# A change to a kernel

A Trainium2 kernel in Tile. Each change is traced through the code before it is run; then its result is given, and at the end why.

## The inputs

From the reference program:

~~~python
D_MODEL = 1024
BATCH = 1
SEQ = 2048
DEPTH = 1
DEC_BATCH = 1
DEC_SEQ = 64
PAST_LEN = 512
CHUNK = 64
D_PLE = 256
D_A = 1024
CONV_W = 3
H_B = 8
K_B = 128
V_B = 128
D_B = H_B * V_B
SPLIT_SIZES = (D_A, D_A, D_A, D_A, H_B * K_B, H_B * K_B, D_B, D_B, D_MODEL, D_MODEL)
N_IN = 4 * D_A + 2 * H_B * K_B + 2 * D_B + 2 * D_MODEL
EPS = 1e-6
QK_SCALE = K_B ** -0.5
kernel_name = 'hybrid_shortconv_hgrn2_stream_step'
_drawn_inputs = setup_inputs
def setup_inputs(seed: int = 0) -> dict:
    key = jax.random.key(seed)
    ks = jax.random.split(key, 20)
    nrm = jax.random.normal
    f32 = jnp.float32
    return {
        'x_prompt': nrm(ks[0], (BATCH, SEQ, D_MODEL), f32),
        'x_sample': nrm(ks[1], (DEC_BATCH, DEC_SEQ, D_MODEL), f32),
        'state_conv': nrm(ks[2], (DEPTH, DEC_BATCH, CONV_W - 1, D_A), f32),
        'state_hgrn': 0.5 * nrm(ks[3], (DEPTH, DEC_BATCH, H_B, K_B, V_B), f32),
        'p_prompt': nrm(ks[4], (DEPTH, BATCH, SEQ, D_PLE), f32),
        'p_sample': nrm(ks[5], (DEPTH, DEC_BATCH, DEC_SEQ, D_PLE), f32),
        'w_in': nrm(ks[6], (DEPTH, D_MODEL, N_IN), f32) * D_MODEL ** -0.5,
        'conv_w': nrm(ks[7], (DEPTH, CONV_W, D_A), f32) * CONV_W ** -0.5,
        'lb_raw': 0.1 * nrm(ks[8], (DEPTH + 1, H_B * K_B), f32),
        'g_pre': 1.0 + 0.05 * nrm(ks[9], (DEPTH, D_MODEL), f32),
        'g_onorm': 1.0 + 0.05 * nrm(ks[10], (DEPTH, D_B), f32),
        'w_a_out': nrm(ks[11], (DEPTH, D_A, D_MODEL), f32) * D_A ** -0.5,
        'w_b_out': nrm(ks[12], (DEPTH, D_B, D_MODEL), f32) * D_B ** -0.5,
        'w_o': nrm(ks[13], (DEPTH, D_MODEL, D_MODEL), f32) * D_MODEL ** -0.5,
        'g_post': 1.0 + 0.05 * nrm(ks[14], (DEPTH, D_MODEL), f32),
        'g_ple': 1.0 + 0.05 * nrm(ks[15], (DEPTH, D_MODEL), f32),
        'w_ple_gate': nrm(ks[16], (DEPTH, D_MODEL, D_MODEL), f32) * D_MODEL ** -0.5,
        'w_ple_proj': nrm(ks[17], (DEPTH, D_PLE, D_MODEL), f32) * D_PLE ** -0.5,
    }
def setup_inputs(seed=0):
    import zlib
    import numpy as np
    out = dict(_drawn_inputs(seed))
    spreads = {}
    factors = {'g_ple': 8.0}
    for name, (base, spread) in spreads.items():
        noise = np.random.default_rng([zlib.crc32(name.encode()), seed]).standard_normal(out[name].shape)
        drawn = base * np.exp(spread * noise) if base else spread * noise
        out[name] = __import__('jax').numpy.asarray(drawn.astype(out[name].dtype))
    for name, factor in factors.items():
        out[name] = (out[name] * factor).astype(out[name].dtype)
    return out
~~~

## The kernel

This version passes the check below. Parts that the changes do not touch are left out, as marked.

~~~python
# ... lines 1 to 4 stand in the diff
import concourse.tile as tile
from concourse import mybir
from concourse.masks import make_identity
from concourse._compat import with_exitstack
F32 = mybir.dt.float32
F32R = mybir.dt.float32r
I32 = mybir.dt.int32
AF = mybir.ActivationFunctionType
ALU = mybir.AluOpType
PSUM = bass.MemoryType.PSUM
DRAM = bass.MemoryType.DRAM
P = 128
D = 1024
KB = D // P
KH = KB // 2
NH = 8
CH = 64
SEQ = 2048
DEC = 64
TOK = SEQ + DEC
PLE = 256
EPS = 1e-6
# ... lines 27 to 45 stand in the diff
                    groups.append(dict(off=o, len=min(2 * CH, b - o), sample=sample, first=t0 + o == 0, end=o + 2 * CH >= b))
# ... lines 47 to 54 stand in the diff
    ("c", "S3", "T3", True, False),
    ("d", "S1", "T1", True, False),
    ("b", "S2", "T2", True, True),
    ("a", "A12", "B21", False, True),
    ("c", "A22", "T4", False, True),
# ... lines 60 to 79 left out
):
    nc = tc.nc
    V, A, G, T, SP = nc.vector, nc.scalar, nc.gpsimd, nc.tensor, nc.sync
    blocks = plan()
    NPART = max(len(b["parts"]) for b in blocks)
    const = ctx.enter_context(tc.tile_pool(name="const", bufs=1))
    wp = ctx.enter_context(tc.tile_pool(name="wp", bufs=4))
    ring = ctx.enter_context(tc.tile_pool(name="ring", bufs=RING))
    small = ctx.enter_context(tc.tile_pool(name="small", bufs=4))
    dram = ctx.enter_context(tc.tile_pool(name="dram", bufs=1, space=DRAM))
    psg = ctx.enter_context(tc.tile_pool(name="psg", bufs=5, space=PSUM))
    psa = ctx.enter_context(tc.tile_pool(name="psa", bufs=3, space=PSUM))
    uid = [0]
# ... lines 93 to 109 stand in the diff
    V.memset(mhalf, -0.5)
    vec = const.tile([P, 9, KB], F32, tag="vec", name="vec")
# ... lines 112 to 120 stand in the diff
    lb0, lb1 = vec[:, 7, :], vec[:, 8, :]
    hist_p = const.tile([P, KB, 2], F32, tag="histp", name="hist_p")
    V.memset(hist_p, 0.0)
    hist_s = const.tile([P, KB, 2], F32, tag="hists", name="hist_s")
    states = [None] * NH
    lone = [const.tile([P, 1, P], F32, tag=f"lone{i}", name=f"lone{i}") for i in range(3)]
    def constants():
        tri = rt(P)
        G.memset(tri, 1.0)
# ... lines 130 to 146 left out
        V.tensor_tensor(tmp, lb, omlb, ALU.add)
        V.reciprocal(tmp, tmp)
        V.tensor_tensor(lb, lb, tmp, ALU.mult)
        V.tensor_scalar(omlb, lb, -1.0, 1.0, ALU.mult, ALU.add)
        V.tensor_scalar(nomlb, lb, 1.0, -1.0, ALU.mult, ALU.add)
# ... lines 152 to 158 stand in the diff
        raw = wp.tile([P, 4, P], F32, tag="raw", name=nm("raw"), bufs=5)
        SP.dma_start(raw, src)
        return raw
    lows, turn = {}, [0]
    def low_tile():
# ... lines 164 to 166 left out
        return wp.tile([P, 4, P], F32R, tag="lo", name=nm("lo"))
    def sum_tile(dt=F32):
        return wp.tile([P, 4, P], dt, tag="s", name=nm("s"), bufs=3)
    def split_w(raw, key=None, queue=SP):
        hi = wp.tile([P, 4, P], F32R, tag="hi", name=nm("hi"))
# ... lines 172 to 176 left out
        lo = wp.tile([P, 4, P], F32R, tag="lo", name=nm("lo"))
# ... lines 178 to 182 left out
    def load_w(idx, anew=False):
        parts = []
        for half_ in range(2):
            raw = load_raw(w_blk[idx, half_])
# ... lines 187 to 190 left out
    last, hooks, copies, adds = [None], [], [None], [None]
# ... lines 192 to 207 left out
    def run(gen, n=None):
        for i, _ in enumerate(gen):
# ... lines 210 to 221 left out
    def combined(i1, i2, first):
        queue = SP if first else G
# ... lines 224 to 240 left out
    def prepare_sums(firsts, ahead):
        groups = [(idx + g, idx + KH + g) for idx in firsts for g in range(KH)]
# ... lines 243 to 249 left out
        def keep(name, i1, s):
# ... lines 251 to 256 left out
        nxt = load(*groups[0])
        yield
        for n, (i1, _) in enumerate(groups):
            a11, a21, a22, a12 = nxt
            if ahead and n + 1 < len(groups):
                nxt = load(*groups[n + 1])
# ... lines 263 to 270 left out
            if not ahead and n + 1 < len(groups):
                nxt = load(*groups[n + 1])
            yield
    def sgroup(i1, i2, hc, sink, first, mid=None, by_k=False):
        w = combined(i1, i2, first)
        ps, got = {}, {}
        def product(n, ks):
            bank, block, operand, start, _ = PRODUCTS[n]
# ... lines 279 to 281 left out
            for k in ks:
                xhi, xlo = hc[operand][k]
                add = partial(T.matmul, ps[bank], skip_group_check=not start)
# ... lines 285 to 291 left out
        for n, (bank, _, _, _, stop) in enumerate(PRODUCTS):
# ... lines 293 to 301 left out
            if n == 3:
                u2 = got[0]
                adds[0] = V.tensor_tensor(u2, u2, ps["b"], ALU.add).ins
            elif n == 4:
                sink(0, 0, ps["a"], None)
            elif n == 5:
                sink(1, 0, u2, ps["c"])
                adds[0] = V.tensor_tensor(got[1], got[1], got[2], ALU.add).ins
                sink(1, 1, u2, got[1])
            elif n == 6:
# ... lines 312 to 318 stand in the diff
        t = hf()
        V.tensor_tensor(t, x, y, ALU.add)
        return t
    def into(dst, x, y):
        if y is None:
            A.copy(dst, x)
        else:
            V.tensor_tensor(dst, x, y, ALU.add)
    def plain_group(i1, i2, hs, sink, raws=None, between=None):
        w, ps = {}, {}
        def split_of(c, h):
            key = ((i1, i2)[c], h)
            raw = raws[c, h] if raws else load_raw(w_blk[key])
# ... lines 332 to 336 left out
        def add(c, ks):
# ... lines 338 to 373 left out
        return narrow(dict(B11=b11, B21=b21, T3=b12, T4=b21, T1=b11, B22=b22)[name])
    def in_turn(stages, operand):
        todo = [(st, n) for st in stages for n in range(7)]
# ... lines 377 to 381 left out
        for i, (st, n) in enumerate(todo):
            if n == 0:
                st["mid"], st["bank"] = [], {}
            xs = made.pop(i)
            for g in range(KH):
# ... lines 387 to 393 left out
                add = partial(T.matmul, ps, skip_group_check=not start)
# ... lines 395 to 424 left out
    def mm3(ps, w, act, k, c, ks=range(KB)):
        hi, lo = w[k // 4]
# ... lines 427 to 429 left out
        last[0] = T.matmul(ps, lo[:, k % 4, :], xhi[:, c], start=False, stop=k == ks[-1]).ins
    def cols_of(s):
        return slice(s["off"], s["off"] + s["n"])
    def gemm(idx, act, segs, anew=False):
# ... lines 434 to 453 left out
    def gemm_by_k(idxs, act, segs, anew=False):
# ... lines 455 to 463 left out
    def gemms(idx0, act, segs, by_k=False, late=KB - 1):
# ... lines 465 to 474 left out
    def tiles_of(n):
        return [(i, min(i * P, n - P)) for i in range((n + P - 1) // P)]
    def rstd_of(ms_ap, out_ap, scale, start=0):
        scaled = V.tensor_scalar(out_ap, ms_ap, scale, EPS, ALU.mult, ALU.add).ins
        shape = [out_ap.shape[0], out_ap.shape[1]]
        G.tensor_tensor(out_ap, out_ap, mhalf[start : start + shape[0], :].to_broadcast(shape), ALU.pow)
        return scaled
    def cols_tile(n):
        return small.tile([P, (n + P - 1) // P], F32, tag=f"cols{n}", name=nm("cols"))
    def spread(cols, n):
        pb = ps_attn()
        with placed():
            for i, o in tiles_of(n):
                T.transpose(pb[:, o : o + P], cols[:, i : i + 1].to_broadcast([P, P]), ident)
        return pb[:, :n]
# ... lines 490 to 496 stand in the diff
        cols = cols_tile(n)
        with placed():
            for i, o in tiles_of(n):
                T.transpose(pc[:, i * P : i * P + P], acc[:, o : o + P], ident)
        nt = cols.shape[1]
        V.tensor_reduce(cols, cols3(pc, nt), axis=mybir.AxisListType.X, op=ALU.add)
        rstd_of(cols, cols, 1.0 / D)
        return cols
    def rms(acc, out, segs, copy=A.copy):
        cols = [col_rstd(acc[:, cols_of(sg)], sg["n"]) for sg in segs]
        yield
        for sg, col in zip(segs, cols):
            copy(out[:, cols_of(sg)], spread(col, sg["n"]))
        yield
    def sum_squares(j, src, acc, n):
        if j == 0:
            A.activation(acc, src, AF.Square)
        else:
            sq = rt(n)
            A.activation(sq, src, AF.Square)
# ... lines 517 to 527 stand in the diff
            for cols, o, i in todo[n : n + 2]:
                xts = [rt(512), rt(512)]
                for q, xt in enumerate(xts):
                    G.dma_start(xt, x_tok[o : o + P, q * 512 : q * 512 + 512])
                nxt.append((cols, i, xts))
            for cols, i, xts in now:
                sc = small.tile([P, 2], F32, tag="ss2", name=nm("ss2"))
                with behind_all(copies):
                    for q, xt in enumerate(xts):
                        A.activation(xt, xt, AF.Square, accum_out=sc[:, q : q + 1])
                V.tensor_tensor(sc[:, 0:1], sc[:, 0:1], sc[:, 1:2], ALU.add)
                rstd_of(sc[:, 0:1], cols[:, i : i + 1], 1.0 / D)
            yield
# ... lines 541 to 551 left out
        hi, lo = split_rt(s)
        hc["T3"].append((half(hi, 1), half(lo, 1)))
        hc["T1"].append((half(hi, 0), half(lo, 0)))
        hi, lo = rt(dt=F32R), rt(dt=F32R)
# ... lines 556 to 561 left out
    def operands(hc, rs, load):
        for i in range(KH):
            pair = []
            for k in (i, i + KH):
                pair.append(load(k))
                scaled_x(pair[-1], k, rs)
            hc["B11"].append(narrow(half(pair[0], 0)))
            sums_of(hc, pair)
            hi, lo = split_rt(pair[1])
            hc["B21"].append((half(hi, 0), half(lo, 0)))
            hc["B22"].append((half(hi, 1), half(lo, 1)))
            yield
    summed = []
    def first_operands(hc, rs, xs, hs):
        ends, added = [], []
        for k in range(KB):
            with behind_all(ends[k - 2][1:] if k >= 2 else ()):
                scaled_x(xs[k], k, rs)
            if k < KH:
                tiles = [rt(dt=F32R) for _ in range(2)]
# ... lines 582 to 610 left out
    def keep_gates(kept, kind, j, outs):
        for q, t in enumerate(outs):
            kept[kind, j + q] = spill(f"g{kind}_", j + q)
            G.dma_start(kept[kind, j + q], t)
    def gates(bl, hc, kept, first):
        groups = [(kind, j) for kind in (GA, GB) for j in range(0, KB, 2)]
        for kind, j in groups[: -1 if first else None]:
            outs = [rt(), rt()]
            sgroup(kind * 8 + j, kind * 8 + j + 1, hc, gate_sink(outs), first, by_k=(kind, j) == groups[0] and not first)
            keep_gates(kept, kind, j, outs)
            yield
# ... lines 622 to 640 stand in the diff
                    into(half(ct, h), x, y)
                    if h == 0:
                        times_u(0, left["v"])
                elif h == 0:
                    left["v"] = x
                else:
                    times_u(1, whole(x, y))
            sgroup(VA * 8 + j, CA * 8 + j, hc, sink_u, first)
# ... lines 649 to 656 stand in the diff
                if c == 1:
                    into(half(b, h), x, y)
                else:
                    A.activation(half(z, h), whole(x, y), AF.Silu)
            if j == KB - 1 and ready is not None:
                ready()
            sgroup(ZA * 8 + j, BA * 8 + j, hc, sink_z, first)
            V.tensor_tensor(conv, conv, b, ALU.mult)
            V.tensor_tensor(conv, conv, z, ALU.mult)
            a.append(split_rt(conv) if first else conv)
    def chunks(t):
# ... lines 668 to 674 stand in the diff
                A.activation(half(sf, h), whole(x, y), AF.Sigmoid)
            else:
                into(half(qe, h), x, y)
        if hs and hd == 0:
            plain_group(FF * 8, QQ * 8, hs, sink_f)
        else:
            sgroup(FF * 8 + hd, QQ * 8 + hd, hc, sink_f, first)
        lg, b, eq = rt(), rt(), rt()
        A.activation(lg, sf, AF.Ln, bias=lb[:, hd : hd + 1], scale=omlb[:, hd : hd + 1])
        A.activation(sf, sf, AF.Identity, bias=omlb[:, hd : hd + 1], scale=nomlb[:, hd : hd + 1])
# ... lines 685 to 693 stand in the diff
                A.activation(eq, lg, AF.Exp)
                exps = A.activation(lg, lg, AF.Exp, scale=-1.0).ins
            with tc.issue_after(exps):
                A.activation(qe, qe, AF.Silu)
            V.tensor_tensor(f[:, 1:nch], r[:, 1:nch], chunks(eq)[:, : nch - 1, CH - 1], ALU.mult)
            V.tensor_copy(f[:, 0:1], r[:, 0:1])
            for g in bl["groups"]:
                if g["sample"]:
                    c = g["off"] // CH
# ... lines 703 to 718 stand in the diff
        def sink_v(c, h, x, y):
            if c == 1:
                into(half(vt, h), x, y)
            else:
                A.activation(half(z, h), whole(x, y), AF.Silu)
        sgroup(ZB * 8 + hd, IV * 8 + hd, hc, sink_v, first, mid=scaled)
        return dict(eq=eq, f=f, ka=ka, kb=kb, qe=qe, qx=qx, vt=vt, z=z, last=bl["last"], carry=None)
    def cols3(t, nt):
        return t[:, : nt * P].rearrange("p (g c) -> p g c", c=P)
    def head_attn(ip, gs, d, hd):
        nt, ln = len(gs), gs[0]["len"]
        o0, n = gs[0]["off"], nt * ln
        qe, z, att = d["qe"], d["z"], atts[ip]
        single = ln < P
        assert nt == 1 or not single
        rows = slice(P - ln, P)
        def tile3(i=None):
            if single and i is not None:
                return lone[i]
            if nt == 1:
                return small.tile([P, 1, P], F32, tag="one", name=nm("one"), bufs=5)
            return cols3(rt(nt * P), nt)
        def cols(t, g):
            end = g["off"] + ln
            return t[:, end - P : end]
        def firsts(t, o, n):
            return t[:, o : o + n * P].rearrange("p (g c t) -> p g c t", c=2, t=CH)[:, :, 0, :]
        p_k, p_v = ps_attn(), ps_attn()
        with placed():
            for i, g in enumerate(gs):
                T.transpose(p_k[:, i * P : i * P + P], cols(d["kb"], g), ident)
            for i, g in enumerate(gs):
                T.transpose(p_v[:, i * P : i * P + P], cols(d["vt"], g), ident)
# ... lines 752 to 761 stand in the diff
        with placed():
            for i, g in enumerate(gs):
                o = g["off"]
                if not single and i % 2 == 0:
                    m = min(2, nt - i)
                    T.matmul(firsts(p_a, i * P, m), d["ka"][:, o // 2 : o // 2 + P], firsts(qe, o, m), start=True, stop=True)
                T.matmul(p_a[:, i * P + CH : i * P + P], cols(d["kb"], g), qe[:, o + ln - CH : o + ln], start=True, stop=True)
        pa3 = cols3(p_a, nt)
# ... lines 770 to 776 stand in the diff
        yield
        p_u = ps_attn()
        with placed():
            for i in range(nt):
# ... lines 781 to 785 left out
            cur = small.tile([P, P], F32, tag="s0", name=nm("s0"), bufs=1)
# ... lines 787 to 818 left out
        on = tile3(2)
# ... lines 820 to 833 left out
    def path_b(bl, hc, first, kept, fills, hs):
# ... lines 835 to 837 left out
        for hd in range(NH):
            d = head_prep(bl, hc, hd, first, hs)
            if not (first and hd == 0):
                next(fills, None)
            assert not hooks
            attn = [head_attn(i, gs, d, hd) for i, gs in enumerate(bl["parts"])]
            hooks.extend([None] * 3 if first and hd == 0 else [])
            for step in range(4):
                hooks.extend(partial(next, g) for g in attn)
                if step == 2:
# ... lines 848 to 856 stand in the diff
            if held is not None:
                hi, lo = held[j]
            else:
                raw = wp.tile([P, 4, P], F32, tag="raw", name=nm("raw"), bufs=5)[:, :2, :]
                SP.dma_start(raw, w_ple[j])
                with tc.high_priority():
                    hi = wp.tile([P, 4, P], F32R, tag="hi", name=nm("hi"))[:, :2, :]
                    lo = low_tile()[:, :2, :]
                    A.copy(hi, raw)
# ... lines 866 to 872 stand in the diff
                    last[0] = T.matmul(pp, lo[:, k, :], xhi[:, c], start=False, stop=k == 1).ins
                with tc.high_priority():
                    if shared and j < 4 and s is bl["segs"][1]:
                        V.tensor_copy(t[:, c], pp)
                    else:
                        copied = copies[0] = A.copy(t[:, c], pp).ins
            if bl["last"]:
                kept["p", j] = t
            else:
                kept["p", j] = spill("p", j)
                G.dma_start(kept["p", j], t)
                if not shared:
                    lows["p", j] = dram.tile([P, 2, P], F32, tag=f"lop{j}", name=nm("low"), bufs=1)
                    SP.dma_start(lows["p", j], lo.bitcast(F32))
            with behind_all((copied,) if hooks else ()):
                hook()
            yield
    def reload(d, pace=False):
        t = rt()
        dma = G.dma_start(t, d)
        if pace:
            paced(dma)
        return t
    def merge(bl, a, kept, extra):
        segs = bl["segs"]
        ob, m, mg, loaded = [], [], [], {}
        def fetch(kind, j):
            if j < KB:
                loaded[kind, j] = reload(kept[kind, j])
# ... lines 902 to 925 left out
    def merge_in_turn(a, kept, mg, made):
# ... lines 927 to 936 left out
        def loads(idx, n):
            kind, tiles = {
# ... lines 939 to 945 left out
            if kind is not None:
                tiles.extend(reload(kept[kind, j], n >= 0) for j in range(len(tiles), len(tiles) + KH))
        return [
            dict(idx=W_A, raw=a, sink=sink_a, anew=("A11", "A12")),
            dict(idx=W_B, raw=ob, sink=sink_b, anew=("A11", "A12")),
        ], loads
    def final_out(segs, mg, xo, acc, late):
        for j, pss in enumerate(gemms(W_O, mg, segs, True, late)):
            xo.append(rt())
# ... lines 955 to 964 stand in the diff
        begun = set()
# ... lines 966 to 990 stand in the diff
            for i in (j - 1,) if 0 < j < KB - 1 else (j - 1, j) if j else ():
                sum_squares(i, xo[i][:, c], acc2[:, c], n)
            yield
        yield from rms(acc2, rs2, segs, copy)
        for j in range(KB):
            xj = xo[j][:, c]
            if kept is not None:
                kept["x", j] = spill("x", j)
                G.dma_start(kept["x", j], xo[j])
            if len(h2) <= j:
                h2.append(rt() if raw else (rt(dt=F32R), rt(dt=F32R)))
            t = h2[j] if raw else rt()
            V.scalar_tensor_tensor(t[:, c], xj, g_ple[:, j : j + 1], rs2[:, c], ALU.mult, ALU.mult)
            if not raw:
                split(t[:, c], h2[j][0][:, c], h2[j][1][:, c])
            elif kept is not None:
                kept["h2", j] = spill("h2", j)
                G.dma_start(kept["h2", j], t)
                h2[j] = None
            yield
    def final_gate(bl, segs, h2, kept, queue=G):
        def fetch(j):
            return [reload(kept[kind, j]) for kind in "xp"] if j < KB else None
        nxt = fetch(0)
        for j in range(KB):
            pss = gemm(W_G + j, h2, segs)
            (xj, pj), nxt = nxt, fetch(j + 1)
            t = rt()
            for s, ps in zip(segs, pss):
# ... lines 1020 to 1026 stand in the diff
            for j in range(len(h2), len(h2) + KH):
                hi, lo = rt(dt=F32R), rt(dt=F32R)
                paced(G.dma_start(lo.bitcast(F32), kept["h2", j]))
                h2.append((hi, lo))
            yield
            for hi, lo in h2[-KH:]:
                split(lo.bitcast(F32), hi, lo)
            yield
    def gate_in_turn(bl, h2, xo, kept):
        def sink(g, c, h, x, y):
            j = g + c * KH
            v = whole(x, y)
            gate = hf() if y is None else v
# ... lines 1040 to 1047 stand in the diff
            with behind_all(m for m in copies + adds if m is not None):
                for gen, n in todo:
                    run(gen, n)
        for counts in zip_longest(*(plan for _, plan in plans), fillvalue=0):
            todo = [(gen, n) for (gen, _), n in zip(plans, counts) if n]
            hooks.append(partial(steps, todo) if todo else None)
    kepts = [{} for _ in blocks]
    A.dma_start(vec, vecs)
    A.dma_start(hist_s, hist0)
    with tc.high_priority():
        ph0 = load_p(blocks[0], SP)
        raws = [rt(4 * P).rearrange("p (j k c) -> p j k c", j=2, c=P) for _ in range(KH)]
        raws = [raw[:, j] for raw in raws for j in range(2)]
        xs, w1 = [], {}
        def ask_ple(*js):
            for j in js:
                SP.dma_start(raws[j], w_ple[j])
# ... lines 1065 to 1071 stand in the diff
        ask_ple(0, 1)
        ask_x(2)
        ask_ple(2, 3)
        ask_x(2)
        ask_ple(4, 5)
# ... lines 1077 to 1079 left out
        ph1 = load_p(blocks[1], SP)
        ask_w(0)
        ask_w(1)
        held = []
        def held_split(j):
            both = rt(4 * P, F32R).rearrange("p (h k c) -> p h k c", h=2, c=P)
# ... lines 1086 to 1092 stand in the diff
            done = [held_split(j) for j in range(2)][-1]
    first_ple = ple(blocks[0], ph, kepts[0], held, True)
    acc, rs = rt(), rt()
    def add_square(k):
        sq = rt() if k else acc
        ends = [A.activation(sq, xs[k], AF.Square).ins]
        if k:
            ends.append(V.tensor_tensor(acc, acc, sq, ALU.add).ins)
        return ends
    for n, ks in enumerate(((0,), (1, 2), (3, 4), (5,), (6,), (7,))):
        with behind_all(done):
            for k in ks:
                done = add_square(k)
        with placed():
            run(first_ple, 1)
# ... lines 1108 to 1124 stand in the diff
        run(ops, 1)
        with placed():
            run(second_ple, 1)
    outs = [rt(), rt()]
    with behind_all(done):
        plain_group(GB * 8 + KB - 2, GB * 8 + KB - 1, hs, gate_sink(outs), w1, next_k)
    keep_gates(kepts[0], GB, KB - 2, outs)
    run(second_ple)
    run(ops)
    constants()
    fills = gates(blocks[0], hc, kepts[0], True)
# ... lines 1136 to 1147 stand in the diff
                if 1 <= j <= 4:
                    next(rows, None)
                if j >= 3:
                    next(sums_, None)
                yield
        def ready():
            a_first.extend(narrow(half(t, 0)) for t in a[:KH])
        path_a(bl, hc, a, first, side(rows, iter(()) if first else sums_ahead), None if first else ready)
# ... lines 1156 to 1158 left out
        mg, xo, h2, acc = [], [], [], rt()
        if first:
            mg = merge(bl, a, kept, sums_ahead)
        else:
            parts = [None] * KB
            def made(j, h):
                if nxt:
                    if parts[j] is None:
                        parts[j] = rt(dt=F32R), rt(dt=F32R)
                    split(half(mg[j], h), *(half(t, h) for t in parts[j]))
            stages, loads = merge_in_turn(a, kept, mg, made)
# ... lines 1170 to 1194 stand in the diff
            if first:
                run(final_gate(bl, segs, h2, kept))
# ... lines 1197 to 1203 stand in the diff
            assert not hooks
            first_rows = [narrow(half(t, 0)) for t in h2[:KH]]
            run(in_turn([gate_in_turn(bl, h2, xo, kept)], first_rows))
    G.dma_start(conv_p, hist_p)
    G.dma_start(conv_s, hist_s)
def kernel(**inputs):
    import numpy as np
    import concourse.bacc as bacc
# ... lines 1212 to 1222 left out
    rows = [i[k][0] for k in ("g_pre", "g_onorm", "g_post", "g_ple")] + list(i["conv_w"][0]) + list(i["lb_raw"])
    vecs = np.stack(rows).reshape(9, KB, P).transpose(2, 0, 1)
    arrays = dict(
        x_tok=x,
        x_fm=x.T,
        p_fm=p.T,
# ... lines 1229 to 1232 left out
        s0=i["state_hgrn"][0, 0],
# ... lines 1234 to 1243 left out
    conv = [np.ascontiguousarray(r[k].transpose(2, 1, 0)).reshape(1, 1, 2, D) for k in ("conv_p", "conv_s")]
    st = [r[k].reshape(1, 1, NH, P, P) for k in ("hgrn_p", "hgrn_s")]
    xp = np.concatenate([y[:CUT], y[CUT + DEC :]], 0).reshape(1, SEQ, D)
    return xp, y[CUT : CUT + DEC].reshape(1, DEC, D), conv[0], st[0], conv[1], st[1]
~~~

## The check

Each version is built for the chip and then run in the instruction-level simulator with its race detector on. The run must end, and the outputs must be finite and agree with the reference within bounds. A version can fail by a data race, a semaphore race, a deadlock, NaN or inf, wrong values, a read of memory that it has not written, or a refusal by the build. The simulator fills memory that was never written with NaN and refuses most reads of bytes that still belong to an earlier tile. Tile gives a tile its slot at its first write; tiles of one tag take their slots in the order in which the code first writes them, while other ready work may be reordered; a deadlock over slots is found when the kernel is built.

## Change 1, to the kernel above

~~~diff
--- before.py
+++ after.py
@@ -1,4 +1,4 @@
-from contextlib import ExitStack, nullcontext
+from contextlib import ExitStack, contextmanager, nullcontext
 from functools import partial
 from itertools import zip_longest
 import concourse.bass as bass
@@ -27,19 +27,19 @@
 QK_SCALE = 128 ** -0.5
 VA, BA, CA, ZA, QQ, FF, IV, ZB, GA, GB = range(10)
 W_A, W_B, W_O, W_G = 80, 88, 96, 104
-CUT = 1344
-BN = 704
-HN = BN // 2
-NB = TOK // BN
-RING = 49
+SIZES = (768, 704, 640)
+CUT = SIZES[0] + SIZES[1] - DEC
+BMAX = max(SIZES)
+HMAX = BMAX // 2
+RING = 47
 HALVES = 9
 LEAD = 7
 def plan():
-    out = []
-    for t0 in range(0, TOK, BN):
+    out, t0 = [], 0
+    for n in SIZES:
         runs, groups = [], []
         for lo, hi, sample in ((0, CUT, False), (CUT, CUT + DEC, True), (CUT + DEC, TOK, False)):
-            a, b = max(lo, t0) - t0, min(hi, t0 + BN) - t0
+            a, b = max(lo, t0) - t0, min(hi, t0 + n) - t0
             if a < b:
                 runs.append((a, b - a, sample))
                 for o in range(a, b, 2 * CH):
@@ -47,8 +47,9 @@
         npair = sum(g["len"] == 2 * CH for g in groups)
         assert all(g["len"] == 2 * CH for g in groups[:npair])
         parts = [groups[i : min(i + 4, npair)] for i in range(0, npair, 4)] + [[g] for g in groups[npair:]]
-        halves = [dict(t0=t0 + o, off=o, n=HN) for o in (0, HN)]
-        out.append(dict(t0=t0, n=BN, runs=runs, npair=npair, parts=parts, groups=groups, segs=halves, last=t0 + BN == TOK))
+        halves = [dict(t0=t0 + o, off=o, n=n // 2) for o in (0, n // 2)]
+        out.append(dict(t0=t0, n=n, runs=runs, npair=npair, parts=parts, groups=groups, segs=halves, last=t0 + n == TOK))
+        t0 += n
     return out
 PRODUCTS = (
     ("a", "A11", "B11", True, False),
@@ -93,17 +94,32 @@
     def nm(s):
         uid[0] += 1
         return f"{s}_{uid[0]}"
-    def rt(n=BN, dt=F32):
-        t = ring.tile([P, BN + 4], dt, tag="r", name=nm("r"))
-        return t if n is None else t[:, :n]
-    def hf(n=HN):
-        return ring.tile([P, HN + 32], F32, tag="hf", name=nm("hf"), bufs=HALVES)[:, :n]
+    wide = [blocks[0]["n"]]
+    @contextmanager
+    def width_of(bl):
+        before, wide[0] = wide[0], bl["n"]
+        try:
+            yield
+        finally:
+            wide[0] = before
+    def of_block(bl, gen):
+        while True:
+            with width_of(bl):
+                try:
+                    next(gen)
+                except StopIteration:
+                    return
+            yield
+    def rt(n=None, dt=F32):
+        return ring.tile([P, BMAX + 4], dt, tag="r", name=nm("r"))[:, : n or wide[0]]
+    def hf(n=None):
+        return ring.tile([P, HMAX], F32, tag="hf", name=nm("hf"), bufs=HALVES)[:, : n or wide[0] // 2]
     def ps_attn():
         return psa.tile([P, 512], F32, tag="pa", name=nm("pa"))
     def ps_gemm():
-        return psg.tile([P, 512], F32, tag="pg", name=nm("pg"))[:, :HN]
+        return psg.tile([P, 512], F32, tag="pg", name=nm("pg"))[:, : wide[0] // 2]
     def spill(kind, j):
-        return dram.tile([P, BN], F32, tag=f"{kind}{j}", name=nm(kind), bufs=2)
+        return dram.tile([P, BMAX], F32, tag=f"{kind}{j}", name=nm(kind), bufs=2)[:, : wide[0]]
     ident = const.tile([P, P], F32, tag="ident", name="ident")
     make_identity(nc, ident)
     mhalf = const.tile([P, 1], F32, tag="mhalf", name="mhalf")
@@ -112,9 +128,9 @@
     g_pre, g_on, g_post, g_ple = (vec[:, i, :] for i in range(4))
     cw = [vec[:, 4 + i, :] for i in range(3)]
     caus = const.tile([P, 2, P], I32, tag="caus", name="caus")
-    keep = const.tile([P, BN], F32, tag="keep", name="keep")
+    keep = const.tile([P, BMAX], F32, tag="keep", name="keep")
     atts = [
-        const.tile([P, max(len(b["parts"][i]) for b in blocks), P], F32, tag=f"att{i}", name=f"att{i}") for i in range(NPART)
+        const.tile([P, max(len(b["parts"][i]) for b in blocks if i < len(b["parts"])), P], F32, tag=f"att{i}", name=f"att{i}") for i in range(NPART)
     ]
     lbt = const.tile([P, 4, KB], F32, tag="lbt", name="lbt")
     lb, omlb, nomlb, tmp = (lbt[:, i, :] for i in range(4))
@@ -152,7 +168,7 @@
     def split(src, hi, lo):
         return A.copy(hi, src).ins, V.tensor_tensor(lo, src, hi.bitcast(F32), ALU.subtract).ins
     def split_rt(src):
-        hi, lo = rt(dt=F32R), rt(dt=F32R)
+        hi, lo = (rt(src.shape[-1], F32R) for _ in range(2))
         split(src, hi, lo)
         return hi, lo
     def load_raw(src):
@@ -312,7 +328,8 @@
                 sink(0, 1, u2, ps["d"])
             hook()
     def half(t, h):
-        return t[:, h * HN : (h + 1) * HN]
+        w = t.shape[-1] // 2
+        return t[:, h * w : (h + 1) * w]
     def whole(x, y):
         if y is None:
             return x
@@ -490,7 +507,7 @@
     def spread_all(cols):
         rs = rt()
         for h in range(2):
-            A.copy(half(rs, h), spread(cols[h], HN))
+            A.copy(half(rs, h), spread(cols[h], wide[0] // 2))
         return rs
     def col_rstd(acc, n):
         pc = ps_attn()
@@ -517,11 +534,11 @@
             V.tensor_tensor(acc, acc, sq, ALU.add)
     def load_x(bl, k):
         t = rt()
-        G.dma_start(t, x_fm[k * P : (k + 1) * P, bl["t0"] : bl["t0"] + BN])
+        G.dma_start(t, x_fm[k * P : (k + 1) * P, bl["t0"] : bl["t0"] + bl["n"]])
         return t
     def row_rstd(bl, out):
-        out.extend(cols_tile(HN) for _ in bl["segs"])
-        todo = [(cols, s["t0"] + o, i) for cols, s in zip(out, bl["segs"]) for i, o in tiles_of(HN)]
+        out.extend(cols_tile(s["n"]) for s in bl["segs"])
+        todo = [(cols, s["t0"] + o, i) for cols, s in zip(out, bl["segs"]) for i, o in tiles_of(s["n"])]
         nxt = []
         for n in range(0, len(todo) + 2, 2):
             now, nxt = nxt, []
@@ -622,19 +639,19 @@
     def path_a(bl, hc, a, first, extra, ready=None):
         for j in range(KB):
             next(extra, None)
-            n = bl["n"]
+            n, w = bl["n"], bl["n"] // 2
             pos = [r[0] + 2 * i for i, r in enumerate(bl["runs"])]
             hists = [hist_s if r[2] else hist_p for r in bl["runs"]]
-            ct, u, conv = rt(), rt(None), rt()
+            ct, u, conv = rt(), rt(n + 2 * len(bl["runs"])), rt()
             for q, hist in zip(pos, hists):
                 G.tensor_copy(u[:, q : q + 2], hist[:, j, :])
             left = {}
             def times_u(h, v):
                 for (o, ln, _), q in zip(bl["runs"], pos):
-                    lo, hi = max(o, h * HN), min(o + ln, (h + 1) * HN)
+                    lo, hi = max(o, h * w), min(o + ln, (h + 1) * w)
                     if lo < hi:
                         V.tensor_tensor(
-                            u[:, q + 2 + lo - o : q + 2 + hi - o], v[:, lo - h * HN : hi - h * HN], ct[:, lo:hi], ALU.mult
+                            u[:, q + 2 + lo - o : q + 2 + hi - o], v[:, lo - h * w : hi - h * w], ct[:, lo:hi], ALU.mult
                         )
             def sink_u(c, h, x, y):
                 if c == 1:
@@ -649,8 +666,8 @@
             for (o, ln, _), q, hist in zip(bl["runs"], pos, hists):
                 d = conv[:, o : o + ln]
                 A.mul(d, u[:, q : q + ln], cw[0][:, j : j + 1])
-                for w in (1, 2):
-                    V.scalar_tensor_tensor(d, u[:, q + w : q + w + ln], cw[w][:, j : j + 1], d, ALU.mult, ALU.add)
+                for i in (1, 2):
+                    V.scalar_tensor_tensor(d, u[:, q + i : q + i + ln], cw[i][:, j : j + 1], d, ALU.mult, ALU.add)
                 G.tensor_copy(hist[:, j, :], u[:, q + ln : q + ln + 2])
             z, b = rt(), rt()
             def sink_z(c, h, x, y):
@@ -668,7 +685,7 @@
         return t.rearrange("p (c t) -> p c t", t=CH)
     def head_prep(bl, hc, hd, first, hs):
         n, npair = bl["n"], bl["npair"]
-        nch, np1 = n // CH, npair * P
+        nch, np1, nsw = n // CH, npair * P, npair // 2 * 2
         sf, qe = rt(), rt()
         def sink_f(c, h, x, y):
             if c == 0:
@@ -685,9 +702,9 @@
         V.tensor_tensor_scan(b, keep[:, :n], lg, 0.0, ALU.mult, ALU.add)
         ref = chunks(b)[:, :, CH // 2 - 1 : CH // 2]
         V.tensor_tensor(chunks(lg), chunks(b), ref.to_broadcast([P, nch, CH]), ALU.subtract)
-        qc = small.tile([P, 2, BN // CH], F32, tag="qc", name=nm("qc"))
+        qc = small.tile([P, 2, BMAX // CH], F32, tag="qc", name=nm("qc"))
         f, r = qc[:, 0, :nch], qc[:, 1, :nch]
-        ka, kb, qx, vt, z = hf(HN + 32), rt(), rt(), rt(), rt()
+        ka, kb, qx, vt, z = hf(HMAX), rt(), rt(), rt(), rt()
         def scaled(after):
             with tc.issue_after(after):
                 A.activation(r, ref.rearrange("p c o -> p (c o)"), AF.Exp)
@@ -703,16 +720,20 @@
                     V.tensor_copy(f[:, c : c + 1], r[:, c : c + 1])
             f1, f2 = f[:, 0 : 2 * npair : 2], f[:, 1 : 2 * npair : 2]
             ka3 = ka[:, : (nch + 1) // 2 * CH].rearrange("p (g t) -> p g t", t=CH)
-            two = kb[:, : 4 * P].rearrange("p (c q t) -> p c q t", q=4, t=CH)
-            rest = kb[:, 4 * P : np1].rearrange("p (g c t) -> p g c t", c=2, t=CH)[:, :, 0, :]
+            two = kb[:, : nsw * P].rearrange("p (c q t) -> p c q t", q=4, t=CH)
             def pairs(x, at):
-                return x[:, : 4 * P].rearrange("p (c e h t) -> p c e h t", e=2, h=2, t=CH)[:, :, :, at, :]
+                return x[:, : nsw * P].rearrange("p (c e h t) -> p c e h t", e=2, h=2, t=CH)[:, :, :, at, :]
             V.tensor_tensor(ka3, chunks(sf)[:, 0:nch:2, :], chunks(lg)[:, 0:nch:2, :], ALU.mult)
             V.tensor_tensor(two[:, :, 1:3, :], pairs(sf, 1), pairs(lg, 1), ALU.mult)
-            V.tensor_tensor(kb[:, 4 * P :], sf[:, 4 * P :], lg[:, 4 * P :], ALU.mult)
-            by = f2[:, :4].rearrange("p (c e) -> p c e", e=2).unsqueeze(3).to_broadcast([P, 2, 2, CH])
-            V.tensor_tensor(two[:, :, 0:4:3, :], ka3[:, :4, :].rearrange("p (c e) t -> p c e t", e=2), by, ALU.mult)
-            V.tensor_tensor(rest, ka3[:, 4:npair, :], f2[:, 4:npair].unsqueeze(2).to_broadcast([P, npair - 4, CH]), ALU.mult)
+            if n > nsw * P:
+                V.tensor_tensor(kb[:, nsw * P :], sf[:, nsw * P :], lg[:, nsw * P :], ALU.mult)
+            by = f2[:, :nsw].rearrange("p (c e) -> p c e", e=2).unsqueeze(3).to_broadcast([P, nsw // 2, 2, CH])
+            V.tensor_tensor(two[:, :, 0:4:3, :], ka3[:, :nsw, :].rearrange("p (c e) t -> p c e t", e=2), by, ALU.mult)
+            if npair > nsw:
+                rest = kb[:, nsw * P : np1].rearrange("p (g c t) -> p g c t", c=2, t=CH)[:, :, 0, :]
+                V.tensor_tensor(rest, ka3[:, nsw:npair, :], f2[:, nsw:npair].unsqueeze(2).to_broadcast([P, 1, CH]), ALU.mult)
+                if nch == 2 * npair:
+                    V.memset(ka[:, nch // 2 * CH : nch // 2 * CH + CH], 0.0)
             V.tensor_tensor(f2, f2, f1, ALU.mult)
             V.scalar_tensor_tensor(qe, qe, QK_SCALE, eq, ALU.mult, ALU.mult)
             V.tensor_tensor(chunks(qx), chunks(qe), f.unsqueeze(2).to_broadcast([P, nch, CH]), ALU.mult)
@@ -752,10 +773,10 @@
         kt, v = tile3(0), tile3(1)
         A.copy(kt[rows], cols3(p_k, nt)[rows])
         pv3 = cols3(p_v, nt)
-        if nt == 4:
-            A.copy(v[:, 0:4:2, :], pv3[:, 0:4:2, :])
-            A.copy(v[:CH, 1:4:2, :], pv3[CH:, 1:4:2, :])
-            A.copy(v[CH:, 1:4:2, :], pv3[:CH, 1:4:2, :])
+        if nt % 2 == 0:
+            A.copy(v[:, 0:nt:2, :], pv3[:, 0:nt:2, :])
+            A.copy(v[:CH, 1:nt:2, :], pv3[CH:, 1:nt:2, :])
+            A.copy(v[CH:, 1:nt:2, :], pv3[:CH, 1:nt:2, :])
         else:
             A.copy(v[rows], pv3[rows])
         p_a = ps_attn()
@@ -770,7 +791,7 @@
         if single:
             V.copy_predicated(att[CH:, :1, CH:], caus[CH:, :1, CH:], pa3[CH:, :, CH:])
         elif nt == 1:
-            V.copy_predicated(att, caus[:, :1], pa3)
+            V.copy_predicated(att[:, :1], caus[:, :1], pa3)
         else:
             att4, pa4 = (x.rearrange("p (c e) t -> p c e t", e=2) for x in (att[:, :nt], pa3))
             V.copy_predicated(att4, caus.unsqueeze(1).to_broadcast([P, nt // 2, 2, P]), pa4)
@@ -848,9 +869,9 @@
                     hooks.extend([None] * (2 if first and hd == 0 else 1))
             hooks.append(partial(keep_z, hd, d["z"]))
     def load_p(bl, queue):
-        raws = [rt(), rt()]
+        raws = [rt(bl["n"]), rt(bl["n"])]
         for k, raw in enumerate(raws):
-            queue.dma_start(raw, p_fm[k * P : (k + 1) * P, bl["t0"] : bl["t0"] + BN])
+            queue.dma_start(raw, p_fm[k * P : (k + 1) * P, bl["t0"] : bl["t0"] + bl["n"]])
         return raws
     def ple(bl, ph, kept, held=None, shared=False):
         for j in range(KB):
@@ -866,7 +887,7 @@
                     SP.dma_start(lo.bitcast(F32), lows["p", j])
             t = rt()
             for s in bl["segs"]:
-                pp, c = ps_attn()[:, :HN], cols_of(s)
+                pp, c = ps_attn()[:, : s["n"]], cols_of(s)
                 for k, (xhi, xlo) in enumerate(ph):
                     T.matmul(pp, hi[:, k, :], xhi[:, c], start=k == 0, stop=False)
                     T.matmul(pp, hi[:, k, :], xlo[:, c], start=False, stop=False)
@@ -955,10 +976,10 @@
             for s, ps in zip(segs, pss):
                 A.copy(xo[j][:, cols_of(s)], ps)
             if j < KB - 2:
-                sum_squares(j, xo[j], acc, BN)
+                sum_squares(j, xo[j], acc, wide[0])
             yield
         for j in range(KB - 2, KB):
-            sum_squares(j, xo[j], acc, BN)
+            sum_squares(j, xo[j], acc, wide[0])
         yield
     def out_in_turn(mg, xo, acc):
         xo.extend(rt() for _ in range(KB))
@@ -966,25 +987,25 @@
         def sink(g, c, h, x, y):
             v = half(xo[g + c * KH], h)
             into(v, x, y)
-            sum_squares(int(h in begun), v, half(acc, h), HN)
+            sum_squares(int(h in begun), v, half(acc, h), wide[0] // 2)
             begun.add(h)
         return dict(idx=W_O, raw=mg, sink=sink, anew=())
-    def final_norm(bl, segs, xo, acc, h2, kept, raw=False):
-        c = slice(segs[0]["off"], segs[-1]["off"] + HN)
-        n = len(segs) * HN
-        acc2, rs, rs2 = rt(), rt(), rt()
-        xks = []
-        def fetch():
-            j = len(xks)
-            if j < KB:
-                xks.append(rt())
-                G.dma_start(xks[j][:, c], x_fm[j * P : (j + 1) * P, segs[0]["t0"] : segs[0]["t0"] + n])
-        for _ in range(3 if bl["last"] else 4):
-            fetch()
+    def final_norm(bl, segs, xo, acc, h2, kept, raw=False, common=None):
+        common = {} if common is None else common
+        if not common:
+            common.update(tiles=[rt(), rt(), rt()], xks=[])
+        c = slice(segs[0]["off"], segs[-1]["off"] + segs[-1]["n"])
+        n = len(segs) * segs[0]["n"]
+        (acc2, rs, rs2), xks = common["tiles"], common["xks"]
+        ahead = 3 if bl["last"] else 4
+        def fetch(upto):
+            while len(xks) < min(upto, KB):
+                xks.append(load_x(bl, len(xks)))
+        fetch(ahead)
         copy = V.tensor_copy if bl["last"] else A.copy
         yield from rms(acc, rs, segs, copy)
         for j in range(KB):
-            fetch()
+            fetch(ahead + j + 1)
             xj = xo[j][:, c]
             V.scalar_tensor_tensor(xj, xj, g_post[:, j : j + 1], rs[:, c], ALU.mult, ALU.mult)
             V.tensor_tensor(xj, xj, xks[j][:, c], ALU.add)
@@ -1020,7 +1041,7 @@
                 A.activation(t[:, cols_of(s)], ps, AF.Sigmoid)
             V.tensor_tensor(t, pj, t, ALU.mult)
             V.tensor_tensor(t, t, xj, ALU.add)
-            queue.dma_start(y_fm[j * P : (j + 1) * P, bl["t0"] : bl["t0"] + BN], t)
+            queue.dma_start(y_fm[j * P : (j + 1) * P, bl["t0"] : bl["t0"] + bl["n"]], t)
             yield
     def rows_again(kept, h2):
         for _ in range(2):
@@ -1040,8 +1061,9 @@
             A.activation(gate, v, AF.Sigmoid)
             V.tensor_tensor(gate, gate, half(kept["p", j], h), ALU.mult)
             V.tensor_tensor(gate, gate, half(xo[j], h), ALU.add)
-            o = bl["t0"] + h * HN
-            (SP if (c, h) == (0, 1) else G).dma_start(y_fm[j * P : (j + 1) * P, o : o + HN], gate)
+            w = bl["n"] // 2
+            o = bl["t0"] + h * w
+            (SP if (c, h) == (0, 1) else G).dma_start(y_fm[j * P : (j + 1) * P, o : o + w], gate)
         return dict(idx=W_G, raw=h2, sink=sink, anew=())
     def spread_out(*plans):
         def steps(todo):
@@ -1065,7 +1087,7 @@
         def ask_x(n):
             for k in range(len(xs), len(xs) + n):
                 xs.append(rt())
-                SP.dma_start(xs[k], x_fm[k * P : (k + 1) * P, :BN])
+                SP.dma_start(xs[k], x_fm[k * P : (k + 1) * P, : wide[0]])
         def ask_w(h):
             for c in range(2):
                 w1[c, h] = load_raw(w_blk[GB * 8 + KB - 2 + c, h])
@@ -1086,7 +1108,7 @@
             held.append((both[:, 0], both[:, 1]))
             return split(raws[j], *held[j])
         def split_p(raws):
-            out = [(rt(dt=F32R), rt(dt=F32R)) for _ in raws]
+            out = [tuple(rt(raw.shape[-1], F32R) for _ in range(2)) for raw in raws]
             return out, [split(raw, *hl) for raw, hl in zip(raws, out)][-1]
         ph, done = split_p(ph0)
         with behind_all(done):
@@ -1108,17 +1130,17 @@
         with behind_all(done):
             done = held_split(n + 2)
     with behind_all((*done, *copies)):
-        cols = [col_rstd(half(acc, h), HN) for h in range(2)]
+        cols = [col_rstd(half(acc, h), wide[0] // 2) for h in range(2)]
         ph, done = split_p(ph1)
     with placed():
         run(first_ple, 1)
     with behind_all(done):
-        cols = [spread(col, HN) for col in cols]
+        cols = [spread(col, wide[0] // 2) for col in cols]
         done = A.copy(half(rs, 0), cols[0]).ins, V.tensor_copy(half(rs, 1), cols[1]).ins
     run(first_ple)
     hc, hs = new_operands(), []
     ops = first_operands(hc, rs, xs, hs)
-    second_ple = ple(blocks[1], ph, kepts[1], held)
+    second_ple = of_block(blocks[1], ple(blocks[1], ph, kepts[1], held))
     with behind_all(done):
         run(ops, 2)
     def next_k():
@@ -1136,12 +1158,13 @@
     for bi, bl in enumerate(blocks):
         first, kept = bi == 0, kepts[bi]
         segs = bl["segs"]
+        wide[0] = bl["n"]
         path_b(bl, hc, first, kept, fills, hs if first else None)
         run(fills)
         a = []
         nxt = None if bl["last"] else blocks[bi + 1]
         cols, a_first = [], []
-        rows = row_rstd(nxt, cols) if nxt else iter(())
+        rows = of_block(nxt, row_rstd(nxt, cols)) if nxt else iter(())
         sums_ahead = prepare_sums((W_A, W_B), True) if first else prepare_sums((W_O,) if nxt else (W_G,), False)
         def side(rows, sums_):
             for j in range(KB):
@@ -1170,25 +1193,27 @@
             if not nxt:
                 stages.append(out_in_turn(mg, xo, acc))
                 rows2 = []
-                again = rows_again(kepts[bi - 1], rows2)
+                again = of_block(blocks[bi - 1], rows_again(kepts[bi - 1], rows2))
             loads(W_A, -1)
             for idx, n in in_turn(stages, a_first):
                 loads(idx, n)
                 if idx == W_O and n in (0, 2, 3, 5):
                     next(again)
                 if (idx, n) == (W_O, 4):
-                    norms = [final_norm(bl, [s], xo, acc, h2, None, True) for s in segs]
+                    common = {}
+                    norms = [of_block(bl, final_norm(bl, [s], xo, acc, h2, None, True, common)) for s in segs]
                     spread_out((norms[0], (1, 0, 1, 1, 1, 1, 1, 1)))
             if nxt:
                 mg = parts
         if nxt:
             hc = new_operands()
-            ops = operands(hc, spread_all(cols), partial(load_x, nxt))
+            with width_of(nxt):
+                ops = of_block(nxt, operands(hc, spread_all(cols), partial(load_x, nxt)))
             for j, _ in enumerate(final_out(segs, mg, xo, acc, KB - 1 if first else KH - 1)):
                 if j in (1, 3, 5, 7):
                     run(ops, 1)
-            fills = gates(nxt, hc, kepts[bi + 1], False)
-            norm = final_norm(bl, segs, xo, acc, h2, kept, not first)
+            fills = of_block(nxt, gates(nxt, hc, kepts[bi + 1], False))
+            norm = of_block(bl, final_norm(bl, segs, xo, acc, h2, kept, not first))
             spread_out((norm, (0, 1, 0, 1) + (0, 1, 0) * KB + (0, 1, 0, 1) + (0, 1) * KB))
             run(fills, LEAD)
             assert not hooks
@@ -1197,7 +1222,8 @@
         else:
             spread_out((norms[0], (3, 0, 0, 1, 1, 2, 2, 2, 2)), (norms[1], (0, 1, 1, 0, 1, 1, 2, 2, 2, 1, 1, 2, 2, 2, 2)))
             raws = load_p(bl, G)
-            for j, _ in enumerate(final_gate(blocks[bi - 1], segs, rows2, kepts[bi - 1], SP)):
+            gate = final_gate(blocks[bi - 1], blocks[bi - 1]["segs"], rows2, kepts[bi - 1], SP)
+            for j, _ in enumerate(of_block(blocks[bi - 1], gate)):
                 if j == 3:
                     ph = [split_rt(raw) for raw in raws]
             run(ple(bl, ph, kept))
~~~

### Trace

1. Hunks in order.
- `SIZES` (768, 704, 640), `CUT` = 1408, `RING` 49→47; `plan` takes a width per block.
- `wide`, `width_of`, `of_block`; tag `r` 708→772 columns; `hf` stays 384; `ps_gemm` and `spill` are cut to `wide`.
- `keep`, `atts`, `qc` resized; `split_rt`, `half`, `spread_all`, `load_x`, `row_rstd`, `load_p`, `ple` use actual widths.
- `path_a`: width of `u`, loop name `w`→`i`.
- `head_prep`: `nsw`, two branches, a memset on `ka`.
- `head_attn`: `nt % 2`, `att[:, :1]`.
- `final_norm`: shared `common` tiles, full-width `xks`.
- Stores to `y_fm`; the main loop wraps generators.

2. Plan by hand.
- Block 0 (0..768): one run, 6 pairs, parts of 4 and 2, nch 12, nsw 6, halves 384.
- Block 1 (768..1472): runs (0,640) and sample (640,64), 5 pairs, parts 4, 1, single, nch 11, nsw 4, halves 352.
- Block 2 (1472..2112): 5 pairs, parts 4 and 1, nch 10, nsw 4, halves 320.
`atts` hold 4, 2 and 1 groups; the `if i < len(...)` guard covers index 2. The host splits `y` by `CUT`, which follows the new value.

3. Is `ka` read where nothing wrote? The lhsT is `ka[:, o // 2 : o // 2 + P]`, with o = 0, 256, 512, so columns up to 384 are read. `ka3` covers (nch+1)//2·64: 384, 384 and 320. In block 2 `npair > nsw` and `nch == 2 * npair` hold, so `V.memset(ka[:, 320:384], 0.0)` fills the gap. It is an fp32 SBUF write on VectorE, on columns disjoint from the `ka3` write before it and unrelated to the `f2` multiply after it. The memset closes the question.

4. Coverage of `kb`. In block 0, `two` spans 768 columns as c = 3; quarters 1:3 come from `pairs(., 1)` and 0:4:3 from `ka3[:, :6]` times `by` of shape [P,3,2,64]. `f2 = f[:, 1:12:2]` has 6 entries, and both branches are skipped. Block 1 writes 512..704, then `rest` (512..576, one group, broadcast [P,1,64]). Block 2 writes 512..640 the same way. Every column of each width has a writer.

5. The two-group part of block 0. `kb` group 5 is half-swapped because nsw = 6; `nt % 2 == 0` swaps `v[:, 1]` to match. The first matmul (i = 0, m = 2) takes `ka` 256..384, the first chunks of groups 4 and 5, and writes `firsts(p_a, 0, 2)`; the second matmuls fill 64..128 and 192..256. `att4` is [P,1,2,P] against `caus` broadcast to nt//2 = 1. In blocks 1 and 2, `att[:, :1]` uses `caus[:, :1]`, the mask that slot 0 also had in block 0, so the masked-off entries are the same ones. The fill of `atts` and `keep` and the state update are left out.

6. Convolution. `u` is 770, 708 and 642 wide, inside 772. The last read is `u[:, q+ln : q+ln+2]`: 768..770 in block 0; with pos [0, 642], 706..708 in block 1. `times_u` closes over `w`, which the rename to `i` no longer overwrites.

7. Does any tile get the wrong block's width?
- `second_ple`, `rows`, `ops` and `fills` for `nxt` are wrapped, and `spread_all(cols)` is evaluated inside `with width_of(nxt)`: 704, then 640.
- `norm` runs from hooks inside `fills` and is wrapped for `bl`, so `spill("x")` and `spill("h2")` match `xo`; `finally` restores the outer width.
- `again` and `gate` run at 704 with block 1's `segs`, against spills written at 704.
- `load_p`, `split_p` and `split_rt` carry explicit widths.
- `final_out` and block 0's `final_gate` see `wide[0] = bl["n"]`.
No mismatch appears among these; `narrow`, `gemm` and the middle of `in_turn` are left out.

8. PSUM and column tiles. Matmul outputs are at most 384 columns of a 512-column bank. `tiles_of` gives offsets 0,128,256 (384), 0,128,224 (352), 0,128,192 (320): three tiles each, so `row_rstd` keeps 6 entries and 4 steps. The `y_fm` stores of block 2 cover 1472..1792 and 1792..2112.

9. Shared `final_norm` tiles. `norms[0]` starts first and fills `common`; `norms[1]` finds it. They touch columns 0..320 and 320..640 of `acc2`, `rs`, `rs2`; `rs[:, c]` is written by each one's `rms`, and `acc2[:, c]` by its own `sum_squares(0, ...)`. `fetch(ahead + j + 1)` has loaded `xks[j]` over all 640 columns before either half reads it: j = 0 asks for 4, j = 4 for 8, j = 7 is capped at 8. Tile draws the dependencies, and no manual wait was removed.

10. Can 47 slots of tag `r` run out? The first plan gives `norms[0]` 7 steps: two of `rms`, then j = 0..4, which fetch all 8 `xks`. These now stay until `norms[1]` reads them. Late in the `W_O` stage the live count is at most `mg` 8, `xo` 8, `acc` 1, `rows2` 16, `acc2` and `rs` 2, `xks` 8 = 43, plus one `sq` and the operands of `in_turn`, whose lines are left out. In the second plan `xks` plus `h2` peak at 10 (6+4, 4+6, 2+8); with three shared tiles that is 13. Adding `xo` 8, `rows2` 16, two fetched pairs 4, `t` 1, `raws` 2, `sq` 1 gives 45, `acc` being finished after the `rms` of `norms[1]`. The four `ph` tiles come at j == 3, and the hooks per `gemm` are not printed. In block 0 the second attention part now takes ring tiles through `tile3`, about three more. The printed counts stay at or under 47 with thin margin; no cycle follows from them.

11. SBUF bytes per partition.
- Ring 47·3088 = 145136; `hf` 9·1536 = 13824; `wp` 16·2048 = 32768.
- `const`: 512+4+288+1024+3072+3584+128+128+1536 = 10276.
- `small`: 2560+512+384+144+32 = 3632.
The sum is 205636. The Trainium skill, "SBUF — State Buffer", puts the usable size near 208 KiB, leaving about 7,200 bytes before padding. Growth over the passing version is 6368+256+512+32+96 = 7264. Eight head states of 512 bytes would take 4096 of the remainder, but their allocation is left out, so the total cannot be completed. The printed tiles fit.

12. Weighing. No fault is certain on the printed lines. Two are possible, both at build: a slot deadlock on tag `r` (step 10) and lack of SBUF space (step 11), followed by a left-out attention line that assumes the old part sizes. The riskiest new access is the read of `ka[:, 256:384]` in block 2, closed by the `V.memset` under `nch == 2 * npair`. The forecast is a pass, held with moderate confidence.

Verdict before the run: it passes the check (chance of passing: 52 in 100).

### Result

The version deadlocked.

~~~text
DeadlockException: Deadlock detected!
Tile s0_3280_13723 (needed by I-13724, InstDMACopy from kernel.py::808) is waiting for a slot of tag 's0' of pool 'small' (bufs=1); all of that tag's slots are held by s0_3177_13286.
Tile r_2916_12050 (needed by I-12051, InstDMACopy from kernel.py::913) is waiting for a slot of tag 'r' of pool 'ring' (bufs=47); all of that tag's slots are held by r_2496_10214, r_2499_10223, r_2500_10224, r_2501_10227, r_2502_10228, r_2503_10231, r_2504_10232, r_2531_10385, r_2534_10394, r_2535_10395, r_2536_10398, r_2537_10399, r_2538_10402, r_2539_10403, r_2566_10556, r_2569_10565, r_2570_10566, r_2571_10569, r_2572_10570, r_2573_10573, r_2574_10574, r_2599_10721, r_2602_10730, r_2603_10731, r_2604_10734, r_2605_10735, r_2606_10738, r_2607_10739, r_2803_11595, r_2804_11596, r_2835_11681,  [cut]
Tile hi_2958_12288 (needed by I-12290, InstTensorCopy from kernel.py::169) is waiting for a slot of tag 'hi' of pool 'wp' (bufs=4); all of that tag's slots are held by hi_2932_12136, hi_2936_12144, hi_2945_12212, hi_2949_12220.
Tile raw_2987_12446 (needed by I-12447, InstDMACopy from kernel.py::176) is waiting for a slot of tag 'raw' of pool 'wp' (bufs=5); all of that tag's slots are held by raw_2957_12286, raw_2961_12294, raw_2970_12362, raw_2974_12370, raw_2983_12438.
Tile pg_2940_12175 (needed by I-12176, InstMatmult from kernel.py::445) is waiting for a slot of tag 'pg' of pool 'psg' (bufs=5); all of that tag's slots are held by pg_2913_11998, pg_2914_12023, pg_2926_12074, pg_2927_12099, pg_2939_12150.
If the tiles on a line above must be live at the same time, raise bufs= for their tag or give some of them another tag.
  line 1266, in kernel: with tile.TileContext(nc) as tc:
~~~

## Trying a fix

The ring line names `r_2916`, wanted by the DMA of `reload`; its holder list is cut. The visible list opens with four runs of seven numbers, likely the 28 operand tiles of block 1. Block 0's `final_norm` makes `h2` of eight (hi, lo) pairs, 16 more. `final_gate` adds x0 and p0 before its first gemm (`pg_2913`, `pg_2914`), then `fetch(1)` asks for x1 and p1, numbers 2915 and 2916. With x1 that is 28 + 16 + 3 = 47, so p1 waits. `t` is first written after p1, but only the operations on `t` free x0 and p0. Fetching ahead needs 49 slots; `RING` 49→47 set it off, at a place step 10 did not count. A repair must spare two slots. Raising `RING` costs 6176 bytes, so fetching after the add is better. Both callers of `final_gate` are mended thereby.

~~~diff
--- before.py
+++ after.py
@@ -1036,5 +1036,5 @@
         for j in range(KB):
             pss = gemm(W_G + j, h2, segs)
-            (xj, pj), nxt = nxt, fetch(j + 1)
+            xj, pj = nxt
             t = rt()
             for s, ps in zip(segs, pss):
@@ -1042,4 +1042,5 @@
             V.tensor_tensor(t, pj, t, ALU.mult)
             V.tensor_tensor(t, t, xj, ALU.add)
+            nxt = fetch(j + 1)
             queue.dma_start(y_fm[j * P : (j + 1) * P, bl["t0"] : bl["t0"] + bl["n"]], t)
             yield
~~~

Block 0's gate now needs 44 + x, p and `t` = 47 slots. The product frees p, the add frees x, and `t` now precedes the next pair in the order of first writes, so the circle is gone. The count has no slack. The likeliest second fault is the last block's `W_O` stage, where eight shared `xks` stay live beside `rows2` and left-out operand tiles. SBUF space is unchanged by the patch. A pass is somewhat likelier than not. Chance of passing: 56 in 100.

The patched version passed the check.

The run confirms that 47 slots suffice once `fetch(j + 1)` follows the add; it was not run on a chip. The patch cures the fault, but gives up the overlap of the next reloads with gemm `j`; they can still overlap gemm `j + 1`. The 28 operand tiles rest partly on left-out lines. "Both callers of `final_gate` are mended" goes too far: no shortage was shown at the last block's call. The fetch is written later there too, but with free slots nothing makes those reloads wait for the add.

## Why change 1 failed

The rule that decides is Tile's, as the check states it: tiles of one tag are first written in the order in which the code writes them. A later tile of the tag therefore cannot take a slot ahead of a reload that waits, even when its own work would free one. Before the change the same lines needed 49 slots and `RING` was 49, so the prefetch just fitted; nothing else protected it.

On a chip. The build stops while the instructions are being ordered, so no program exists and nothing reaches a chip.

The trace in hindsight. Step 10 asked the right question at the wrong places. It counted two moments of the last block (43 and 45), where no next-block `hc` exists, and concluded "The printed counts stay at or under 47 with thin margin; no cycle follows from them." The unchanged `if first: run(final_gate(bl, segs, h2, kept))` was visited only for width, in step 7.

The printed code pointed to the peak: `operands` fills `hc` before that call and the next `path_b` reads it afterwards, while `h2.append(rt() if raw else (rt(dt=F32R), rt(dt=F32R)))` gives pairs in block 0. Part of `sums_of` is left out, so the exact size of `hc` was likely rather than certain before the run, but this phase had to be counted.

Step 12 listed the slot deadlock on tag `r` as possible, yet its forecast of a pass falls. The sums of step 11 recount correctly. The space fault ranked in step 12 did not occur, and the patched version has the same pool sizes.

To carry over. When a change lowers `bufs` of a shared tag, count live tiles at every phase, unchanged code included; include operands prepared early for the next block, and prefetches written ahead of the tile whose use would free a slot.
